# A change to a kernel

A Trainium2 kernel in raw Bass. Each change is traced through the code before it is run; then its result is given, and at the end why.

## The inputs

From the reference program:

~~~python
D_MODEL = 1024
BATCH = 1
SEQ = 256
DEPTH = 2
HEAD_DIM = 64
ROPE_DIM = HEAD_DIM // 4
ROPE_THETA = 500000.0
NORM_EPS = 1e-6
NEG_INF = -1e30
FORCE_SCORE = 1e6
NSA_HEADS = 8
NSA_KV_GROUPS = 2
NSA_HPG = NSA_HEADS // NSA_KV_GROUPS
CMP_LEN = 32
CMP_STRIDE = 16
SLC_BLOCK = 64
SLC_TOPK = 16
WINDOW = 512
FOX_HEADS = 8
Q_BLOCK = 128
SLC_SUB = 32
NSA_Q = NSA_HEADS * HEAD_DIM
NSA_KV = NSA_KV_GROUPS * HEAD_DIM
NSA_GATES = 3 * NSA_HEADS
FOX_W = FOX_HEADS * HEAD_DIM
A_SPLITS = (NSA_Q, NSA_KV, NSA_KV, NSA_KV, NSA_KV, NSA_KV, NSA_KV, NSA_GATES, FOX_W, FOX_W, FOX_W, FOX_HEADS)
IN_A_WIDTH = sum(A_SPLITS)
MIX_A_WIDTH = NSA_Q + FOX_W
GLA_HEADS = 4
GLA_DK = D_MODEL // 2
GLA_DV = D_MODEL
GLA_DK_HEAD = GLA_DK // GLA_HEADS
GLA_DV_HEAD = GLA_DV // GLA_HEADS
GLA_RANK = 16
GLA_TAU = 16.0
GLA_CHUNK = 64
C_SPLITS = (GLA_DK, GLA_DK, GLA_DV, GLA_DV, GLA_RANK)
IN_C_WIDTH = sum(C_SPLITS)
D_FF = ((8 * D_MODEL // 3 + 127) // 128) * 128
N_EXPERTS = 8
TOP_K = 2
~~~

The reference program's inputs, by name, type and shape:

~~~text
x: float32 [1, 256, 1024]
a_norm: float32 [1, 1024]
a_w_in: float32 [1, 1024, 2848]
a_q_norm: float32 [1, 64]
a_k_norm: float32 [1, 64]
a_pe_k: float32 [1, 32, 64]
a_pe_v: float32 [1, 32, 64]
a_cmp_k_w1: float32 [1, 2048, 64]
a_cmp_k_w2: float32 [1, 64, 64]
a_cmp_v_w1: float32 [1, 2048, 64]
a_cmp_v_w2: float32 [1, 64, 64]
a_gate_bias: float32 [1, 24]
a_fox_q_norm: float32 [1, 64]
a_fox_k_norm: float32 [1, 64]
a_fox_f_bias: float32 [1, 8]
a_w_out: float32 [1, 1024, 1024]
f_norm: float32 [1, 1024]
f_w_gate: float32 [1, 1024, 2816]
f_w_up: float32 [1, 1024, 2816]
f_w_down: float32 [1, 2816, 1024]
c_norm: float32 [1, 1024]
c_w_in: float32 [1, 1024, 3088]
c_w_a2: float32 [1, 16, 512]
c_b_a: float32 [1, 512]
c_o_norm: float32 [1, 256]
c_w_out: float32 [1, 1024, 1024]
m_norm: float32 [1, 1024]
m_router: float32 [1, 1024, 8]
m_w_gate: float32 [1, 8, 1024, 2816]
m_w_up: float32 [1, 8, 1024, 2816]
m_w_down: float32 [1, 8, 2816, 1024]
~~~

## The kernel

This version passes the check below. Parts that the changes do not touch are left out, as marked.

~~~python
from contextlib import ExitStack
import concourse.bass as bass
import numpy as np
from concourse import mybir
F32 = mybir.dt.float32
F32R = mybir.dt.float32r
BF16 = mybir.dt.bfloat16
I32 = mybir.dt.int32
U32 = mybir.dt.uint32
ALU = mybir.AluOpType
ACT = mybir.ActivationFunctionType
AX = mybir.AxisListType
P = 128
SEQ, DM = 256, 1024
NT = SEQ // P
NK = DM // P
HD = 64
NH = 8
NG = 2
# ... lines 20 to 24 left out
NCH = DFF // CH
BLK = 512
# ... lines 27 to 29 left out
NE = 8
CAP = 128
SCATTER, TURN, GATHER = 2, 4, 6
OVER_ROUNDS = 3
GH = 4
GB = 8
# ... lines 36 to 63 left out
R_QN, R_KN, R_FQ, R_FK, R_ON, R_GB, R_FB = 0, 64, 128, 192, 256, 512, 536
# ... lines 65 to 110 left out
def trunk(nc, x_d, w_d, const_d, mask_d, small_d, comp_d, wa2_d, out_d, stop=99):
    ctx = ExitStack()
    with ctx:
# ... lines 114 to 121 left out
        hn = sb("hn", [P, NT, DM])
# ... lines 123 to 127 left out
        msk = msk_bits[:, :].bitcast(BF16)
# ... lines 129 to 134 left out
        oss = sb("oss", [P, NT * GH])
        ors = sb("ors", [P, NT * GH])
# ... lines 137 to 139 left out
        arena = arena_ctx.enter_context(nc.sbuf_tensor("arena", [P, ARENA], F32))
# ... lines 141 to 158 left out
        mident = msk[:, 1024:1024 + P]
        bank = [ctx.enter_context(nc.psum_tensor(f"bank{i}", [P, 512], F32)) for i in range(8)]
# ... lines 161 to 163 left out
        proj = [proj4[:, i, :, :] for i in (5, 0, 2, 3, 4, 1)]
        qT = c0(NH * SEQ).rearrange("p (h n) -> p h n", h=NH)
# ... lines 166 to 174 left out
        pbuf = arena[:, scr0:scr0 + 1024].rearrange("p (b n) -> p b n", b=2)
        ptb = arena[:, scr0 + 1024:scr0 + 2048].rearrange("p (b n) -> p b n", b=2)
        tmpo = arena[:, scr0 + 2048:scr0 + 2560]
        sq = hn[:, :, :].rearrange("p t n -> p (t n)")
        faug = arena[:, scr0:scr0 + 2 * NT * NH * 66].rearrange("p (w t h n) -> p w t h n", w=2, t=NT, h=NH)
# ... lines 180 to 208 left out
        att, atmp = kt[:, 0, :, :], kt[:, 1, :, :]
# ... lines 210 to 250 left out
        over = cf(2 * NE).rearrange("p (w n) -> p w n", w=2)
# ... lines 252 to 265 left out
        S = {n: sem(n) for n in NAMES}
# ... lines 267 to 274 left out
        AU = len(att_units)
# ... lines 276 to 296 left out
        def _(sp):
# ... lines 298 to 302 left out
            for dst, src in ((cst[:, :], const_d[:, :]), (sml[:, :], small_d[:, :])):
                sp.dma_start(dst, src).then_inc(S["const_in"], 16)
            for u in range(3):
                fetch(u)
            for dst, src in ((arena[:, scr0:scr0 + 2176], comp_d[:, :]), (msk_bits[:, :], mask_d[:, :]),
                             (wa2[:, :], wa2_d[:, :])):
                sp.dma_start(dst, src).then_inc(S["late_in"], 16)
# ... lines 310 to 349 left out
        def _(pool):
            chain = [0]
            def link(ins):
                chain[0] += 1
                ins.then_inc(S["pool_chain"], 1)
                pool.wait_ge(S["pool_chain"], chain[0])
            def inv_root(out, in_, width, n, done):
                r = in_.shape[0]
                link(nc.gpsimd.tensor_scalar(in_, in_, 1.0 / width, EPS, ALU.mult, ALU.add))
                nc.gpsimd.tensor_tensor(out, in_, mhalf[0:r, 0:n], ALU.pow).then_inc(S[done], 1)
            link(nc.gpsimd.memset(mhalf[:], -0.5))
            def norm(n):
                pool.wait_ge(S["ss"], NT * (n + 1))
                inv_root(rstd[:], ss[:], DM, NT, "rstd")
            norm(0)
            for i, n in enumerate((8, 16, 16, 16)):
                pool.wait_ge(S["head_ss"], i + 1)
                inv_root(hrs[:, i, 0:n], hss[:, i, 0:n], HD, n, "head_rstd")
                if i == 1:
                    pool.wait_ge(S["kcmp_ss"], 1)
                    inv_root(hrs[0:30, 4, 0:1], hss[0:30, 4, 0:1], HD, 1, "kcmp_rstd")
            if stop >= 3:
                norm(1)
            if stop >= 4:
                norm(2)
                pool.wait_ge(S["x_ready"], 8)
# ... lines 376 to 383 stand in the diff
        def _(pe):
            mm = nc.tensor.matmul
            def mm3(out_, a_hi, a_lo, b_hi, b_lo, start, stop):
                mm(out_, a_hi, b_hi, start=start, stop=False)
                mm(out_, a_hi, b_lo, start=False, stop=False)
                return mm(out_, a_lo, b_hi, start=False, stop=stop)
            def transposes(src, ready):
                for i in range(4):
                    half, t = i // 2, i % 2
                    ready(i)
                    for j in range(4):
                        k = half * 4 + j
                        last = nc.tensor.transpose(bank[i][:, j * P:(j + 1) * P], src[:, t, k * P:(k + 1) * P], ident)
                    last.then_inc(S["hT_psum"], 1)
# ... lines 398 to 400 left out
            def small_products(g, parts, dst):
                for k in range(NK):
                    turned_k(g, k)
                    w = parts[:, k, :, :].rearrange("p w n -> p (w n)")
                    mm(dst, w, hT_hi[:, k, :], start=(k == 0), stop=False)
                    last = mm(dst, w, hT_lo[:, k, :], start=False, stop=(k == NK - 1))
# ... lines 407 to 426 left out
            def in_group(cg):
                if cg >= 2:
                    pe.wait_ge(S["proj"], 2 * (cg - 1))
# ... lines 430 to 433 left out
            pe.wait_ge(S["proj"], 2)
# ... lines 435 to 448 left out
            pe.wait_ge(S["head_done"], 1)
            pe.wait_ge(S["kc"], 4)
            for t in range(NT):
# ... lines 452 to 454 left out
                last.then_inc(S["headT_psum"], 1)
# ... lines 456 to 471 left out
            pe.wait_ge(S["head_done"], 2)
            pe.wait_ge(S["vbd"], 1)
            pe.wait_ge(S["kcmpT"], 1)
            for i in range(4):
                t, half = i // 2, i % 2
                if i < 2:
                    pe.wait_ge(S["headT"], i + 1)
                for j in range(4):
                    h = half * 4 + j
                    last = nc.tensor.transpose(bank[i][0:HD, j * P:(j + 1) * P],
                                               proj[2][:, t, h * HD:(h + 1) * HD], ident)
                last.then_inc(S["headT_psum"], 1)
            pe.wait_ge(S["headT"], 3)
            pe.wait_ge(S["fox_lf"], 1)
            mm(bank[0][:, 0:8], tri, fz[:, 4, 0:8], start=True, stop=True)
            mm(bank[0][:, 8:16], ones, fz[:, 4, 0:8], start=True, stop=False)
            mm(bank[0][:, 8:16], tri, fz[:, 4, 8:16], start=False, stop=True).then_inc(S["cum"], 1)
            pe.wait_ge(S["proj"], 12)
            pe.wait_ge(S["headT"], 6)
            for t in range(NT):
                for h in range(NH):
                    g = h // 4
                    last = mm(bank[6][:, t * P + h * 16:t * P + h * 16 + NCMP], qT[0:HD, h, t * P:(t + 1) * P],
# ... lines 495 to 497 left out
            for i in range(8):
                w, t, half = i // 4, i // 2 % 2, i % 2
                if i % 4 == 0:
                    pe.wait_ge(S["head_done"], 3 + w)
                if i >= 4:
                    pe.wait_ge(S["foxT"], i - 3)
                for j in range(4):
                    h = half * 4 + j
                    last = nc.tensor.transpose(bank[i % 4][0:66, j * P:(j + 1) * P], faug[:, w, t, h, :], ident)
# ... lines 507 to 512 left out
            for t in range(NT):
                mm(bank[4 + t][:, :], pcT[:, t, :], vbd, start=True, stop=True).then_inc(S["cmp_o"], 1)
# ... lines 515 to 530 stand in the diff
                if u >= 2:
                    pe.wait_ge(S["probsT"], u - 1)
                for j in range(4):
                    last = nc.tensor.transpose(bank[2 + u % 2][:, j * P:(j + 1) * P],
                                               pbuf[:, u % 2, j * P:(j + 1) * P], ident)
                last.then_inc(S["probsT_psum"], 1)
            def pv(u):
# ... lines 538 to 542 left out
                for j in range(n):
                    h = h0 + j
                    for kt_ in range(t + 1):
                        if br < 2:
                            v = proj[1][:, kt_, br * P + (h // 4) * HD:br * P + (h // 4 + 1) * HD]
                        else:
                            v = proj[5][:, kt_, h * HD:(h + 1) * HD]
                        m = j * (t + 1) + kt_
                        last = mm(bank[4 + sq_ % 2][:, h * HD:(h + 1) * HD], ptb[:, u % 2, m * P:(m + 1) * P], v,
                                  start=(kt_ == 0), stop=(kt_ == t))
# ... lines 553 to 561 stand in the diff
            pv(AU - 1)
            transposes(hn, lambda i: pe.wait_ge(S["o_done"], 8))
# ... lines 564 to 621 left out
            transposes(hn, lambda i: pe.wait_ge(S["hn"], i % 2 + 1))
# ... lines 623 to 649 left out
            def diagonal(t):
                pe.wait_ge(S["prod"], GB * (t + 1))
                for s_ in range(GB):
                    last = mm(bank[t][:, :], cst[:, C_SEL + GB - s_:C_SEL + GB - s_ + P], prod[:, s_, :],
                              start=(s_ == 0), stop=(s_ == GB - 1))
                last.then_inc(S["diag"], 1)
            def cross(t):
                if t:
                    pe.wait_ge(S["att"], t)
                for h in range(GH):
                    hs = slice(h * P, (h + 1) * P)
                    for i in range(1, NGE):
                        at = h * P + i * GE
                        mm(bank[2][:, at:at + GE], kt[:, i - 1, t, hs], qt[:, 0, t, at:at + GE], start=True, stop=True)
                    for j in range(1, GE // GB):
                        inner = slice(j * GB, (j + 1) * GB)
                        last = mm(bank[3][:, hs].rearrange("p (b r) -> p b r", r=GE)[:, :, inner],
                                  kt[:, NGE - 2 + j, t, hs],
                                  qt[:, 1, t, hs].rearrange("p (b r) -> p b r", r=GE)[:, :, inner],
                                  start=True, stop=True)
                last.then_inc(S["cross"], 1)
            pe.wait_ge(S["gla_vr"], 4)
            diagonal(0)
            group(U_C_IN, 5, (6, 7))
# ... lines 674 to 690 stand in the diff
                              start=True, stop=(t == 0))
                    if t == 1:
                        last = mm(o, far[:, h * P:(h + 1) * P], gv[:, 0, h * 256:(h + 1) * 256],
# ... lines 694 to 700 stand in the diff
                return
            transposes(x, lambda i: pe.wait_ge(S["x_ready"], 8 + i + 1))
            small_products(5, sw_router, bank[4][0:16, 0:SEQ]).then_inc(S["logitsT_psum"], 1)
            pe.wait_ge(S["logitsT"], 1)
            for t in range(NT):
                last = mm(bank[4][:, SEQ + t * 8:SEQ + t * 8 + 8], hact[0:16, 0, t * P:(t + 1) * P],
# ... lines 707 to 709 left out
            mm(bank[1][:, 0:8], tri, picked[:, 0, :], start=True, stop=True)
            mm(bank[1][:, 8:16], ones, picked[:, 0, :], start=True, stop=False)
            mm(bank[1][:, 8:16], tri, picked[:, 1, :], start=False, stop=True)
            mm(bank[1][:, 16:24], ones, picked[:, 0, :], start=True, stop=False)
            mm(bank[1][:, 16:24], ones, picked[:, 1, :], start=False, stop=True).then_inc(S["rank"], 1)
            def gather_rows(e):
                pe.wait_ge(S["disp"], e + 2)
                for half in range(2):
                    c = slice(half * BLK, (half + 1) * BLK)
                    for t in range(NT):
                        mm(bank[6 + half][:, :], disp[:, t, :], hn_hi[:, t, c], start=(t == 0), stop=False)
                        last = mm(bank[6 + half][:, :], disp[:, t, :], hn_lo[:, t, c], start=False, stop=(t == NT - 1))
                    last.then_inc(S["rows_psum"], 1)
            def gather(e, half):
# ... lines 724 to 726 left out
                for j in range(4):
                    c = slice((half * 4 + j) * P, (half * 4 + j + 1) * P)
                    last = nc.tensor.transpose(bank[3][:, j * P:(j + 1) * P], hn[:, 0, c], ident)
# ... lines 730 to 741 left out
            def expert(e, base, par, fresh=False, drain=False, second=False):
# ... lines 743 to 761 left out
                def m_down(c):
# ... lines 763 to 766 left out
                    first, final = c in (0,), c % NCH == NCH - 1
# ... lines 768 to 821 left out
        def _(act):
            A = nc.scalar.activation
            def norm(n):
                for t in range(NT):
# ... lines 826 to 829 left out
                    A(hn[:, t, :], x[:, t, :], ACT.Square, accum_out=ss[:, t:t + 1]).then_inc(S["ss"], 1)
            def split(u):
                act.wait_ge(s_loaded[u % RAW], 16 * (u // RAW + 1))
                if u >= SPLIT:
                    act.wait_ge(S["units_used"], u - SPLIT + 1)
                nc.scalar.copy(whi[:, u % SPLIT, :, :], raw[:, u % RAW, :, :]).then_inc(S["w_hi"], 1)
            def turned(g, gained=True):
                for i in range(4):
                    half, t = i // 2, i % 2
                    if gained:
                        act.wait_ge(S["tmp"], TMP[g] + i + 1)
                        src = esc[:, i % 2, :]
                    else:
                        act.wait_ge(S["hT_psum"], 4 * g + i + 1)
                        src = bank[i][:, :]
                    nc.scalar.copy(hT_hi[:, half * 4:half * 4 + 4, t * P:(t + 1) * P],
                                   src.rearrange("p (k n) -> p k n", k=4)).then_inc(S["hT_hi"], 1)
# ... lines 847 to 851 left out
            for parts, src in small_weights:
                nc.scalar.copy(parts[:, :, 0, :], src).then_inc(S["sw_hi"], 1)
            act.wait_ge(S["rstd"], 1)
            for cg in range(A_IN_CG):
# ... lines 856 to 858 left out
                for t in range(NT):
                    A(proj[cg][:, t, 0:w], bank[4 + 2 * (cg % 2) + t][:, 0:w], ACT.Copy, scale=rstd[:, t:t + 1])\
                      .then_inc(S["proj"], 1)
                if cg < A_IN_CG - 1:
                    split(2 * cg + 5)
                if cg == 2:
                    act.wait_ge(S["hid_in"], 1)
                    A(gel[0:HD, 1, 0:60], gel[0:HD, 2, 0:60], ACT.Tanh, scale=0.7978845608028654).then_inc(S["tanh"], 1)
                    act.wait_ge(S["gate_z"], 1)
                    A(gat, gat, ACT.Exp, scale=-1.0).then_inc(S["gate_e"], 1)
                    act.wait_ge(S["fox_z"], 1)
# ... lines 870 to 875 stand in the diff
                w, t, half = i // 4, i // 2 % 2, i % 2
                act.wait_ge(S["foxT_psum"], i + 1)
                dst = (fqT, fkT)[w]
                nc.scalar.copy(dst[0:66, half * 4:half * 4 + 4, t * P:(t + 1) * P],
                               bank[i % 4][0:66, :].rearrange("p (h n) -> p h n", h=4)).then_inc(S["foxT"], 1)
            for u in range(AU):
                br, t, h0, n = att_units[u]
                kw = (t + 1) * P
                act.wait_ge(S["rowmax"], u + 1)
# ... lines 885 to 891 stand in the diff
            turned(1, False)
            if stop < 2:
# ... lines 894 to 903 left out
            for i, (c, t) in enumerate(steps):
# ... lines 905 to 910 left out
                A(sg[:, i % 2, :], bank[i % 2][:, 0:CH], ACT.Silu, scale=rstd[:, t:t + 1]).then_inc(S["silu"], 1)
                if t:
                    split(freed + 3)
                if i >= 1:
                    act.wait_ge(S["h2T_psum"], i)
                    nc.scalar.copy(h2_hi[:, (i - 1) % 2, :], bank[2][:, 0:CH]).then_inc(S["h2_hi"], 1)
# ... lines 917 to 919 left out
            nc.scalar.copy(h2_hi[:, (n_steps - 1) % 2, :], bank[2][:, 0:CH]).then_inc(S["h2_hi"], 1)
# ... lines 921 to 926 left out
            nc.scalar.copy(a1T[0:32, :], bank[6][0:32, 0:SEQ]).then_inc(S["a1_sb"], 1)
            split(U_C_IN + 3)
            act.wait_ge(S["units_used"], U_C_IN + 2)
            for h in range(GH):
                A(gq[:, :, h * P:(h + 1) * P], bank[h][:, 0:SEQ].rearrange("p (t n) -> p t n", t=NT), ACT.Copy,
# ... lines 932 to 934 left out
            A(ge, ge, ACT.Exp, scale=-1.0).then_inc(S["act_chain"], 1)
            act.wait_ge(S["act_chain"], 2)
            A(ge, ge, ACT.Ln, bias=1.0).then_inc(S["soft"], 1)
            split(U_C_IN + 5)
            act.wait_ge(S["units_used"], U_C_IN + 4)
            for h in range(GH):
                nc.scalar.copy(gk[:, :, h * P:(h + 1) * P], bank[4 + h][:, 0:SEQ].rearrange("p (t n) -> p t n", t=NT))\
                  .then_inc(S["gla_qk"], 1)
            split(U_C_IN + 6)
            def vr(cg):
                act.wait_ge(S["units_used"], U_C_IN + 2 * (cg + 1))
                half = cg % 2
                for t in range(NT):
                    dst = (gv if cg < 4 else gr)[:, t, half * BLK:(half + 1) * BLK]
                    b = bank[(0, 2, 4, 6)[cg - 2] + t]
                    if cg == 4 and t == 0:
                        act.wait_ge(S["cross"], NT)
                    A(dst, b[:, :], ACT.Copy if cg < 4 else ACT.Silu).then_inc(S["gla_vr"], 1)
# ... lines 953 to 966 stand in the diff
                qv = q_view(i)
                A(qv, qv, ACT.Exp).then_inc(S["q_exp"], 1)
            for i in range(NED):
                act.wait_ge(S["k_arg"], i + 1)
                kv = k_view(i)
# ... lines 972 to 981 stand in the diff
            nc.scalar.copy(far, bank[0][:, :]).then_inc(S["far_sb"], 1)
            act.wait_ge(S["prod"], NT * GB)
            for i in range(NT * GH):
                act.wait_ge(S["gla_o"], i // 2 + 1)
                if i >= 2:
                    act.wait_ge(S["gla_ss"], i - 1)
                b = bank[GLA_BANKS[i // 2]]
                A(esc[:, i % 2, 0:256], b[:, i % 2 * 256:(i % 2 + 1) * 256], ACT.Square,
                  accum_out=oss[:, i:i + 1]).then_inc(S["gla_ss"], 1)
# ... lines 991 to 998 left out
            for t in range(NT):
                A(hn_hi[:, t, :], x[:, t, :], ACT.Copy, scale=rstd[:, t:t + 1]).then_inc(S["hn_hi"], 1)
            split(U_MOE + 2)
            act.wait_ge(S["gap"], 1)
            A(ee, ee, ACT.Exp).then_inc(S["gap_exp"], 1)
            def gathered_rows(e):
                for half in range(2):
                    act.wait_ge(S["rows_psum"], (e + 1) * 2 + (half + 1))
                    nc.scalar.copy(hn[:, 0, half * BLK:(half + 1) * BLK], bank[6 + half][:, :]).then_inc(S["rows"], 1)
            def gathered(e, par, half):
                act.wait_ge(S["xg_tmp"], (e + 1) * 2 + (half + 1))
                nc.scalar.copy(hT_hi[:, half * 4:half * 4 + 4, par * P:(par + 1) * P],
# ... lines 1011 to 1016 left out
            def expert(e, base, par, loads, fresh=False, drain=False, second=False):
                def split_unit(pos):
# ... lines 1019 to 1024 left out
                    nc.scalar.copy(whi[:, u % SPLIT, :, :], raw[:, u % RAW, :, :]).then_inc(S["w_hi"], 1)
                def hidden_turned(c):
                    act.wait_ge(S["m_h2T_psum"], e * NCH + (c + 1))
                    nc.scalar.copy(h2_hi[:, (par + c) % 2, :], bank[2][:, 0:CH]).then_inc(S["m_h2_hi"], 1)
# ... lines 1029 to 1034 left out
                for c in range(NCH):
# ... lines 1036 to 1039 left out
                    A(sg[:, (par + c) % 2, :], bank[(par + c) % 2][:, 0:CH], ACT.Silu).then_inc(S["m_silu"], 1)
# ... lines 1041 to 1072 left out
        def _(dve):
            V = nc.vector
            chain = [0]
            def link(ins):
                chain[0] += 1
                ins.then_inc(S["dve_chain"], 1)
                dve.wait_ge(S["dve_chain"], chain[0])
# ... lines 1080 to 1084 left out
            def split(u):
                dve.wait_ge(S["w_hi"], u + 1)
                V.tensor_tensor(wlo[:, u % SPLIT, :, :], raw[:, u % RAW, :, :], whi[:, u % SPLIT, :, :].bitcast(F32),
                                ALU.subtract).then_inc(S["w_lo"], 1)
            def turned(g, gain=None):
                def lower(i):
# ... lines 1091 to 1093 left out
                    src = bank[i][:, :] if gain is None else esc[:, i % 2, :]
                    V.tensor_tensor(hT_lo[at], src.rearrange("p (k n) -> p k n", k=4), hT_hi[at].bitcast(F32),
                                    ALU.subtract).then_inc(S["hT"], 1)
                for i in range(4):
                    half = i // 2
                    dve.wait_ge(S["hT_psum"], 4 * g + i + 1)
                    if gain is not None:
                        if i >= 2:
                            lower(i - 2)
                        gc = R_NORM + NK * gain + 4 * half
# ... lines 1104 to 1110 left out
                if gain is not None:
                    lower(2)
                    lower(3)
            def residual(u0):
                for cg in range(2):
                    for j in ((3, 4), (5,))[cg]:
                        if u0 + j < LIMITS[stop]:
                            split(u0 + j)
                    dve.wait_ge(S["units_used"], u0 + 2 * (cg + 1))
# ... lines 1120 to 1132 stand in the diff
                g1 = bc(bc(sml[:, gain:gain + HD], 1, nh), 1, NT)
                return V.tensor_tensor(dst, s3, g1, ALU.mult)
            def rope(v, tab, nh, ra, rb):
                link(V.tensor_tensor(ra, v[:, :, :, 0:16], bc(tab[:, :, 0:16], 2, nh), ALU.mult))
                V.tensor_tensor(rb[:, :, :, 0:8], v[:, :, :, 8:16], bc(tab[:, :, 16:24], 2, nh), ALU.mult)
                link(V.tensor_tensor(rb[:, :, :, 8:16], v[:, :, :, 0:8], bc(tab[:, :, 24:32], 2, nh), ALU.mult))
                return V.tensor_tensor(v[:, :, :, 0:16], ra, rb, ALU.add)
            def four(buf, nh):
                return buf[:, 0:NT * nh * 16].rearrange("p (t h d) -> p t h d", t=NT, h=nh)
# ... lines 1142 to 1146 left out
            for parts, src in small_weights:
                V.tensor_tensor(parts[:, :, 1, :], src, parts[:, :, 0, :].bitcast(F32), ALU.subtract)\
                 .then_inc(S["sw_lo"], 1)
            for v in range(2):
                dve.wait_ge(S["kc_psum"], v + 1)
                src = bank[v][0:HD, :].rearrange("p (g n) -> p g n", g=NG)
                V.tensor_copy(kc2[0:HD, v, :, :], src).then_inc(S["kc"], 1)
                V.tensor_copy(kc2[HD:P, v, :, 0:SEQ - 1], src[:, :, 1:SEQ]).then_inc(S["kc"], 1)
            dve.wait_ge(S["kc"], 4)
            for v in range(2):
                for g in range(NG):
                    first = kc2[:, v, g, :].rearrange("p (m j w) -> p j m w", j=8, w=2)[:, :, :, 0]
                    pe_ = sml[:, R_PE + 16 * v:R_PE + 16 * (v + 1)]
# ... lines 1160 to 1169 stand in the diff
            V.tensor_tensor(gat.rearrange("p (t n) -> p t n", t=NT), proj[1][:, :, 256:280],
                            bc(sml[:, R_GB:R_GB + 24], 1, NT), ALU.add).then_inc(S["gate_z"], 1)
            link(V.tensor_tensor(fz[:, 0, :].rearrange("p (t n) -> p t n", t=NT), proj[1][:, :, 280:288],
# ... lines 1173 to 1184 left out
            for t in range(NT):
                dve.wait_ge(S["headT_psum"], t + 1)
                V.tensor_copy(keyT[0:HD, :, t * P:(t + 1) * P], bank[t][0:HD, :].rearrange("p (h n) -> p h n", h=4))\
                 .then_inc(S["headT"], 1)
            split(9)
            dve.wait_ge(S["tanh"], 1)
            link(V.tensor_scalar(gel[0:HD, 1, 0:60], gel[0:HD, 1, 0:60], 0.5, 0.5, ALU.mult, ALU.add))
# ... lines 1192 to 1199 stand in the diff
            link(V.tensor_copy(kcm[0:30, 0, :], bank[3][0:30, 0:HD]))
            link(V.tensor_tensor(kcm[0:30, 1, :], kcm[0:30, 0, :], kcm[0:30, 0, :], ALU.mult))
            V.tensor_reduce(hss[0:30, 4, 0:1], kcm[0:30, 1, :], AX.X, ALU.add).then_inc(S["kcmp_ss"], 1)
            rope(qa, tab, NH, four(rA, NH), four(rB, NH)).then_inc(S["head_done"], 1)
            split(11)
            dve.wait_ge(S["kcmp_rstd"], 1)
            link(V.scalar_tensor_tensor(kcm[0:30, 3, :], kcm[0:30, 0, :], hrs[0:30, 4, 0:1], sml[0:30, R_KN:R_KN + HD],
# ... lines 1207 to 1209 left out
            dve.wait_ge(S["head_done"], 2)
            link(V.tensor_tensor(rA[0:30, 0:16], kv[:, 0:16], ct[:, 0:16], ALU.mult))
# ... lines 1212 to 1241 stand in the diff
            V.tensor_scalar(faug[:, 1, :, :, HD + 1:HD + 2], cum, -HD ** 0.5, None, ALU.mult).then_inc(S["aug"], 1)
            dve.wait_ge(S["cmp_s"], 1)
            s16 = sc.rearrange("p t (h n) -> p t h n", h=NH)
# ... lines 1245 to 1248 left out
            link(V.tensor_tensor(s15, bank[6][:, 0:2 * P].rearrange("p (t h n) -> p t h n", t=NT, h=NH)[:, :, :, 0:NCMP],
                                 bc(bias, 2, NH), ALU.add))
            m3 = mc.rearrange("p (t h) -> p t h", t=NT)
            link(V.tensor_reduce(m3, s15, AX.X, ALU.max))
            V.tensor_tensor(s15, s15, bc(m3, 3, NCMP), ALU.subtract).then_inc(S["cmp_d"], 1)
            dve.wait_ge(S["cmp_e"], 1)
            link(V.tensor_reduce(sumc.rearrange("p (t h) -> p t h", t=NT), s15, AX.X, ALU.add))
            V.tensor_tensor(s16, s16, bc(cm01, 2, NH), ALU.mult).then_inc(S["cmp_p"], 1)
            link(V.reciprocal(sumc, sumc))
            g4 = gat.rearrange("p (t h w) -> p t h w", t=NT, h=NH)
# ... lines 1259 to 1264 left out
            def heads(ap):
                return ap.rearrange("p (h d) -> p h d", h=NH)
# ... lines 1267 to 1269 left out
                                ALU.mult).then_inc(S["o_done"], 1)
            def rowmax(u):
# ... lines 1272 to 1278 stand in the diff
                dve.wait_ge(S["pv"], ends_seq[q] + 1)
                o = heads(bank[4 + q % 2][:, :])
# ... lines 1281 to 1284 left out
                    return
                link(V.tensor_tensor(fac[:, q, :], fac[:, q, :], g4[:, t, :, br + 1], ALU.mult))
# ... lines 1287 to 1295 stand in the diff
                V.tensor_copy(ptb[:, u % 2, :], bank[2 + u % 2][:, :]).then_inc(S["probsT"], 1)
                if u - 1 in ends_seq:
# ... lines 1298 to 1334 left out
            for t in range(NT):
                V.tensor_scalar(hn[:, t, :], x[:, t, :], rstd[:, t:t + 1], None, ALU.mult).then_inc(S["hn"], 1)
# ... lines 1337 to 1384 left out
            def diag_arg(d):
                t, s_ = d // GB, d % GB
                b3 = gb[:, t, :].rearrange("p (m r) -> p m r", r=GB)
                q3 = gq[:, t, :].rearrange("p (m r) -> p m r", r=GB)
                k3 = gk[:, t, :].rearrange("p (m r) -> p m r", r=GB)
                w = GB - s_
                e3 = esc[:, d % 2, 0:64 * w].rearrange("p (m r) -> p m r", r=w)
                if d >= 2:
                    dve.wait_ge(S["prod"], d - 1)
                V.tensor_tensor(e3, b3[:, :, s_:GB], b3[:, :, s_:s_ + 1].to_broadcast([P, 64, w]), ALU.subtract)\
                 .then_inc(S["diag_arg"], 1)
                p3 = prod[:, s_, :].rearrange("p (m r) -> p m r", r=GB)
                chain[0] += 1
                V.tensor_tensor(p3[:, :, s_:GB], q3[:, :, s_:GB], k3[:, :, s_:s_ + 1].to_broadcast([P, 64, w]), ALU.mult)\
                 .then_inc(S["dve_chain"], 1)
                return chain[0]
            def diag_mul(d, tag):
                s_ = d % GB
                w = GB - s_
                e3 = esc[:, d % 2, 0:64 * w].rearrange("p (m r) -> p m r", r=w)
                p3 = prod[:, s_, :].rearrange("p (m r) -> p m r", r=GB)
                dve.wait_ge(S["diag_exp"], d + 1)
                dve.wait_ge(S["dve_chain"], tag)
                V.tensor_tensor(p3[:, :, s_:GB], p3[:, :, s_:GB], e3, ALU.mult).then_inc(S["prod"], 1)
            def take_att(t):
                def view(a_, width, lo):
                    return a_.rearrange("p (g n) -> p g n", n=width)[:, :, lo:width]
                dve.wait_ge(S["diag"], t + 1)
                link(V.tensor_tensor(view(att[:, t, :], P, 0), view(bank[t][:, :], P, 0), bc(mbd, 1, GH), ALU.mult))
                m4 = mbe.rearrange("p (b r) -> p b r", r=GE)[:, :, GB:GE].unsqueeze(1).to_broadcast([P, GH, NGE, GE - GB])
                def inner(a_):
                    return a_.rearrange("p (h b r) -> p h b r", h=GH, r=GE)[:, :, :, GB:GE]
                V.tensor_tensor(inner(atmp[:, t, :]), inner(bank[3][:, :]), m4, ALU.mult).then_inc(S["dve_chain"], 1)
                chain[0] += 1
                link(V.tensor_tensor(view(att[:, t, :], P, GE), view(att[:, t, :], P, GE), view(bank[2][:, :], P, GE),
# ... lines 1420 to 1438 stand in the diff
            k_arg(1)
            for i in range(NED):
                if i + 2 < NED:
                    k_arg(i + 2)
                if i < 2:
                    dve.wait_ge(S["q_exp"], i + 1)
                    width = (GE, GB)[i]
# ... lines 1446 to 1448 left out
                        last.then_inc(S["qt"], 1)
# ... lines 1450 to 1461 stand in the diff
            dve.wait_ge(S["cross"], 2)
            take_att(1)
# ... lines 1464 to 1472 stand in the diff
                 .then_inc(S["mixed"], 1)
            turned(4)
            residual(U_C_OUT)
            if stop < 5:
# ... lines 1477 to 1488 stand in the diff
                                     ALU.mult))
# ... lines 1490 to 1504 left out
            for t in range(NT):
# ... lines 1506 to 1511 stand in the diff
            link(V.tensor_scalar(slot[:, :, 0:8], slot[:, :, 0:8], -1.0, None, ALU.add))
            def overflow():
                R = OVER_ROUNDS
                link(V.tensor_scalar(over[:, 0, :], bank[1][:, 16:24], float(CAP), None, ALU.is_gt))
                link(V.tensor_tensor_scan(over[:, 1, :], ones[:, 0:8], over[:, 0, :], 0.0, ALU.mult, ALU.add))
                V.tensor_copy(ovf[:, 0:1], over[:, 1, 7:8])
                link(V.tensor_tensor(osel, bc(over[:, 1, :], 1, R), bc(iota[:, 1:R + 1], 2, NE), ALU.is_equal))
                link(V.tensor_tensor(osel, osel, bc(over[:, 0, :], 1, R), ALU.mult))
                for col in (slot, gate):
                    link(V.tensor_tensor(ovt, bc(col[:, :, 0:NE], 2, R), bc(osel, 1, NT), ALU.mult))
                    link(V.tensor_reduce(col[:, :, NE:NE + R], ovt, AX.X, ALU.add))
                link(V.tensor_scalar(slot[:, :, NE:NE + R], slot[:, :, NE:NE + R], -float(CAP), None, ALU.add))
                link(V.tensor_tensor(osel, osel, bc(iota[:, 0:NE], 1, R), ALU.mult))
                link(V.tensor_reduce(ovf[:, 1:1 + R], osel, AX.X, ALU.add))
                V.tensor_copy(ovi[:, :], ovf[0:1, :]).then_inc(S["route"], 1)
# ... lines 1527 to 1598 left out
                    scattered(e, range(4))
            prepare(-1)
# ... lines 1601 to 1609 stand in the diff
                expert(e + 1, U_MOE + 2 * EXP_UNITS, 0)
            expert(NE - 1, U_MOE + (NE - 1) * EXP_UNITS, 1, drain=True)
# ... lines 1612 to 1616 left out
def pack_blocks(w, order=None):
# ... lines 1618 to 1629 left out
def consumed():
    order = [(0, b) for b in range(8)]
    for c in range(1, NCH):
        order += [(c, b) for b in range(8)] + [(c - 1, b) for b in range(8, 12)]
    order += [(NCH - 1, b) for b in range(8, 12)]
    return np.array([o[0] for o in order]), np.array([o[1] for o in order])
def layout(inp):
# ... lines 1637 to 1639 left out
    qa, kc, vc, ksl, vsl, kwn, vwn, ga, qb, kb, vb, fb = np.split(w, cut, axis=1)
    first = pack_blocks(np.concatenate([kc, vc, ksl, kwn], axis=1))
# ... lines 1642 to 1651 left out
    for e in range(NE):
# ... lines 1653 to 1655 left out
        for i, first in enumerate((at, at + 1, at + 8)):
            stream[first:first + EXP_UNITS:CHUNK_UNITS] = units[:, i]
    small = np.zeros((P, R_END), np.float32)
    for at, name in ((R_QN, "a_q_norm"), (R_KN, "a_k_norm"), (R_FQ, "a_fox_q_norm"), (R_FK, "a_fox_k_norm"),
# ... lines 1660 to 1664 left out
    small[:, R_BA:R_BA + GH] = a(inp["c_b_a"])[0].reshape(GH, P).T
# ... lines 1666 to 1675 left out
ARENA = 15616
TMP = {0: 0, 2: 4, 3: 8, 5: 12}
# ... lines 1678 to 1684 stand in the diff
    from concourse.bass_utils import run_bass_kernel_spmd
    nc = bacc.Bacc("TRN2", target_bir_lowering=False, num_devices=1)
# ... lines 1687 to 1694 left out
~~~

## The check

Each version is built for the chip and then run in the instruction-level simulator with its race detector on. The run must end, and the outputs must be finite and agree with the reference within bounds. A version can fail by a data race, a semaphore race, a deadlock, NaN or inf, wrong values, a read of memory that it has not written, or a refusal by the build. The simulator fills memory that was never written with NaN and refuses most reads of bytes that still belong to an earlier tile.

## Change 1, to the kernel above

~~~diff
--- before.py
+++ after.py
@@ -376,8 +376,9 @@
                 nc.gpsimd.memset(kt, 0.0).then_inc(S["kt_zero"], 1)
                 pool.wait_ge(S["decay"], 1)
                 nc.gpsimd.memset(prod, 0.0).then_inc(S["prod_zero"], 1)
-                pool.wait_ge(S["gla_ss"], NT * GH)
-                inv_root(ors[:], oss[:], 256, NT * GH, "gla_rstd")
+                for t in range(NT):
+                    pool.wait_ge(S["gla_ss"], GH * (t + 1))
+                    inv_root(ors[:, t * GH:(t + 1) * GH], oss[:, t * GH:(t + 1) * GH], 256, GH, "gla_rstd")
             if stop >= 5:
                 norm(3)
         @block.tensor
@@ -515,16 +516,17 @@
             def qk(u):
                 br, t, h0, n = att_units[u]
                 kw = (t + 1) * P
-                if u >= 2:
-                    pe.wait_ge(S["probs"], u - 1)
-                mm(bank[u % 2][:, :], mident, msk[:, 512 * t:512 * t + 512], start=True, stop=False)
+                b = bank[SCORE_BANKS[u % 3]]
+                if u >= 3:
+                    pe.wait_ge(S["probs"], u - 2)
+                mm(b[:, :], mident, msk[:, 512 * t:512 * t + 512], start=True, stop=False)
                 for j in range(n):
                     h = h0 + j
                     if br < 2:
                         q, k = qT[0:HD, h, t * P:(t + 1) * P], keyT[0:HD, br * 2 + h // 4, 0:kw]
                     else:
                         q, k = fqT[0:66, h, t * P:(t + 1) * P], fkT[0:66, h, 0:kw]
-                    last = mm(bank[u % 2][:, j * kw:(j + 1) * kw], q, k, start=False, stop=(j == n - 1))
+                    last = mm(b[:, j * kw:(j + 1) * kw], q, k, start=False, stop=(j == n - 1))
                 last.then_inc(S["scores"], 1)
             def turn(u):
                 pe.wait_ge(S["probs"], u + 1)
@@ -553,9 +555,10 @@
                 last.then_inc(S["pv"], 1)
             pe.wait_ge(S["foxT"], 8)
             qk(0)
+            qk(1)
             for u in range(AU):
-                if u + 1 < AU:
-                    qk(u + 1)
+                if u + 2 < AU:
+                    qk(u + 2)
                 turn(u)
                 if u >= 1:
                     pv(u - 1)
@@ -674,17 +677,18 @@
             pe.wait_ge(S["kt"], 1)
             pe.wait_ge(S["qt"], 1)
             cross(0)
+            cross(1)
             diagonal(1)
-            cross(1)
             pe.wait_ge(S["far_ops"], 1)
             for h in range(GH):
                 last = mm(bank[0][:, h * P:(h + 1) * P], kbar[:, h * P:(h + 1) * P], qbar[:, h * P:(h + 1) * P],
                           start=True, stop=True)
             last.then_inc(S["far_psum"], 1)
             pe.wait_ge(S["gla_vr"], 8)
-            pe.wait_ge(S["att"], 2)
-            pe.wait_ge(S["far_sb"], 1)
             for t in range(NT):
+                pe.wait_ge(S["att"], t + 1)
+                if t:
+                    pe.wait_ge(S["far_sb"], 1)
                 for h in range(GH):
                     o = bank[GLA_BANKS[2 * t + h // 2]][:, h % 2 * 256:(h % 2 + 1) * 256]
                     last = mm(o, att[:, t, h * P:(h + 1) * P], gv[:, t, h * 256:(h + 1) * 256],
@@ -694,7 +698,7 @@
                                   start=False, stop=True)
                     if h % 2:
                         last.then_inc(S["gla_o"], 1)
-            transposes(hn, lambda i: pe.wait_ge(S["mixed"], NT * GH))
+            transposes(hn, lambda i: pe.wait_ge(S["mixed"], GH * (i % 2 + 1)))
             group(U_C_OUT, 0, (4, 5), turn=4)
             group(U_C_OUT, 1, (6, 7))
             if stop < 5:
@@ -870,6 +874,11 @@
                     A(fz[:, 2, :], fz[:, 1, :], ACT.Exp, scale=-1.0).then_inc(S["act_chain"], 1)
                     act.wait_ge(S["act_chain"], 1)
                     A(fz[:, 3, :], fz[:, 2, :], ACT.Ln, bias=1.0).then_inc(S["fox_l"], 1)
+            for i in range(4):
+                t, half = i // 2, i % 2
+                act.wait_ge(S["headT_psum"], 3 + i)
+                nc.scalar.copy(qT[0:HD, half * 4:half * 4 + 4, t * P:(t + 1) * P],
+                               bank[i][0:HD, :].rearrange("p (h n) -> p h n", h=4)).then_inc(S["headT"], 1)
             act.wait_ge(S["cmp_d"], 1)
             A(sc, sc, ACT.Exp, scale=HD ** -0.5).then_inc(S["cmp_e"], 1)
             for i in range(8):
@@ -885,7 +894,7 @@
                 if u >= 2:
                     act.wait_ge(S["probsT_psum"], u - 1)
                 for j in range(n):
-                    last = A(pbuf[:, u % 2, j * kw:(j + 1) * kw], bank[u % 2][:, j * kw:(j + 1) * kw], ACT.Exp,
+                    last = A(pbuf[:, u % 2, j * kw:(j + 1) * kw], bank[SCORE_BANKS[u % 3]][:, j * kw:(j + 1) * kw], ACT.Exp,
                              scale=HD ** -0.5, bias=negm[:, seq_of(u), h0 + j:h0 + j + 1],
                              accum_out=sums[:, seq_of(u), h0 + j:h0 + j + 1])
                 last.then_inc(S["probs"], 1)
@@ -953,14 +962,14 @@
             split(U_C_IN + 7)
             split(U_C_IN + 8)
             vr(2)
-            def diagonals(t):
-                for d in range(GB * t, GB * (t + 1)):
+            def diagonals(first, last):
+                for d in range(first, last):
                     act.wait_ge(S["diag_arg"], d + 1)
                     e_ = esc[:, d % 2, 0:(GB - d % GB) * 64]
                     A(e_, e_, ACT.Exp).then_inc(S["diag_exp"], 1)
                     if d in DIAG_SPLITS:
                         split(U_C_IN + DIAG_SPLITS[d])
-            diagonals(0)
+            diagonals(0, GB)
             vr(3)
             for i in range(2):
                 act.wait_ge(S["q_arg"], i + 1)
@@ -972,10 +981,11 @@
                 A(kv, kv, ACT.Exp).then_inc(S["k_exp"], 1)
                 if i in CROSS_SPLITS:
                     split(U_C_IN + CROSS_SPLITS[i])
-            diagonals(1)
+            diagonals(GB, GB + FAR_AT)
             act.wait_ge(S["far_arg"], 1)
             A(kbar, kbar, ACT.Exp).then_inc(S["far_exp"], 1)
             A(qbar, gb[:, 1, :], ACT.Exp).then_inc(S["far_exp"], 1)
+            diagonals(GB + FAR_AT, 2 * GB)
             vr(4)
             vr(5)
             act.wait_ge(S["far_psum"], 1)
@@ -1120,13 +1130,16 @@
                     for t in range(NT):
                         xs = x[:, t, cg * BLK:(cg + 1) * BLK]
                         V.tensor_tensor(xs, xs, bank[4 + 2 * cg + t][:, :], ALU.add).then_inc(S["x_ready"], 1)
-            def head_norm(src, nh, which, gain, dst, order):
+            def head_squares(src, nh, which, order):
                 n = NT * nh
                 dve.wait_ge(S["head_done"], order - 1)
                 s3 = sq[:, 0:n * HD].rearrange("p (r d) -> p r d", d=HD).rearrange("p (t h) d -> p t h d", t=NT)
                 link(V.tensor_tensor(s3, src, src, ALU.mult))
                 V.tensor_reduce(hss[:, which, 0:n], sq[:, 0:n * HD].rearrange("p (r d) -> p r d", d=HD), AX.X, ALU.add)\
                  .then_inc(S["head_ss"], 1)
+            def head_scale(src, nh, which, gain, dst, order):
+                n = NT * nh
+                s3 = sq[:, 0:n * HD].rearrange("p (r d) -> p r d", d=HD).rearrange("p (t h) d -> p t h d", t=NT)
                 dve.wait_ge(S["head_rstd"], order)
                 r3 = hrs[:, which, 0:n].rearrange("p (t h) -> p t h", t=NT)
                 link(V.tensor_tensor(s3, src, bc(r3, 3, HD), ALU.mult))
@@ -1160,10 +1173,11 @@
                     V.tensor_tensor(blkT[:, v, 0:8, g, :], first[:, :, 0:NCMP], bc(pe_[:, 0:8], 2, NCMP), ALU.add)
                     V.tensor_tensor(blkT[:, v, 8:16, g, :], first[:, :, 1:NCMP + 1], bc(pe_[:, 8:16], 2, NCMP),
                                     ALU.add).then_inc(S["blk"], 1)
-            split(6)
             tab = cst[:, C_ROPE:C_ROPE + 64].rearrange("p (t n) -> p t n", t=NT)
             keys = proj[0][:, :, 256:512].rearrange("p t (h d) -> p t h d", h=4)
-            link(head_norm(keys, 4, 0, R_KN, keys, 1))
+            head_squares(keys, 4, 0, 1)
+            split(6)
+            link(head_scale(keys, 4, 0, R_KN, keys, 1))
             split(7)
             rope(keys, tab, 4, four(rA, 4), four(rB, 4)).then_inc(S["head_done"], 1)
             dve.wait_ge(S["proj"], 4)
@@ -1192,8 +1206,9 @@
             V.tensor_tensor(gel[0:HD, 3, 0:60], gel[0:HD, 1, 0:60], xh, ALU.mult).then_inc(S["gelu"], 1)
             dve.wait_ge(S["proj"], 6)
             qa = proj[2][:, :, :].rearrange("p t (h d) -> p t h d", h=NH)
-            link(head_norm(qa, NH, 1, R_QN, qa, 2))
+            head_squares(qa, NH, 1, 2)
             split(10)
+            link(head_scale(qa, NH, 1, R_QN, qa, 2))
             dve.wait_ge(S["cmp2"], 1)
             V.tensor_copy(vcmp[0:NCMP, :, :], bank[3][0:NCMP, HD:3 * HD].rearrange("p (g d) -> p g d", g=NG))\
              .then_inc(S["cmp2_sb"], 1)
@@ -1212,30 +1227,31 @@
             V.tensor_tensor(rB[0:30, 0:8], kv[:, 8:16], ct[:, 16:24], ALU.mult)
             link(V.tensor_tensor(rB[0:30, 8:16], kv[:, 0:8], ct[:, 24:32], ALU.mult))
             V.tensor_tensor(kv[:, 0:16], rA[0:30, 0:16], rB[0:30, 0:16], ALU.add).then_inc(S["kcmp"], 1)
+            def fox(w):
+                return proj[3 + w][:, :, :].rearrange("p t (h d) -> p t h d", h=NH)
+            def fox_scale(w):
+                head_scale(fox(w), NH, 2 + w, (R_FQ, R_FK)[w], faug[:, w, :, :, 0:HD], 3 + w).then_inc(S["head_done"], 1)
+                V.memset(faug[:, w, :, :, HD + 1 - w:HD + 2 - w], 1.0)
+            dve.wait_ge(S["proj"], 8)
+            head_squares(fox(0), NH, 2, 3)
             split(12)
             dve.wait_ge(S["vrep"], 1)
             V.tensor_tensor(vbd.rearrange("p (h d) -> p h d", h=NH), bc(bank[2][:, 0:HD], 1, NH),
                             bc(cst[:, C_HMASK:C_HMASK + 8], 2, HD), ALU.mult).then_inc(S["vbd"], 1)
             dve.wait_ge(S["kcmpT_psum"], 1)
             V.tensor_copy(kcmpT[0:HD, 0:30], bank[3][0:HD, 256:286]).then_inc(S["kcmpT"], 1)
-            split(13)
-            split(14)
-            for i in range(4):
-                t, half = i // 2, i % 2
-                dve.wait_ge(S["headT_psum"], 3 + i)
-                V.tensor_copy(qT[0:HD, half * 4:half * 4 + 4, t * P:(t + 1) * P],
-                              bank[i][0:HD, :].rearrange("p (h n) -> p h n", h=4)).then_inc(S["headT"], 1)
+            fox_scale(0)
+            dve.wait_ge(S["proj"], 10)
+            head_squares(fox(1), NH, 3, 4)
             dve.wait_ge(S["fox_l"], 1)
             V.scalar_tensor_tensor(fz[:, 4, :], fz[:, 0, :], 0.0, fz[:, 3, :], ALU.min, ALU.subtract)\
              .then_inc(S["fox_lf"], 1)
             dve.wait_ge(S["gate_e"], 1)
             link(V.tensor_scalar(gat, gat, 1.0, None, ALU.add))
             link(V.reciprocal(gat, gat))
-            for w, gain in ((0, R_FQ), (1, R_FK)):
-                dve.wait_ge(S["proj"], 8 + 2 * w)
-                src = proj[3 + w][:, :, :].rearrange("p t (h d) -> p t h d", h=NH)
-                head_norm(src, NH, 2 + w, gain, faug[:, w, :, :, 0:HD], 3 + w).then_inc(S["head_done"], 1)
-                V.memset(faug[:, w, :, :, HD + 1 - w:HD + 2 - w], 1.0)
+            split(13)
+            fox_scale(1)
+            split(14)
             dve.wait_ge(S["cum"], 1)
             cum = bank[0][:, 0:16].rearrange("p (t h) -> p t h", t=NT).unsqueeze(3)
             V.tensor_scalar(faug[:, 0, :, :, HD:HD + 1], cum, HD ** 0.5, None, ALU.mult)
@@ -1272,7 +1288,7 @@
                 br, t, h0, n = att_units[u]
                 dve.wait_ge(S["scores"], u + 1)
                 m = negm[:, seq_of(u), h0:h0 + n]
-                link(V.tensor_reduce(m, bank[u % 2][:, :].rearrange("p (h n) -> p h n", h=n), AX.X, ALU.max))
+                link(V.tensor_reduce(m, bank[SCORE_BANKS[u % 3]][:, :].rearrange("p (h n) -> p h n", h=n), AX.X, ALU.max))
                 V.tensor_scalar(m, m, -HD ** -0.5, None, ALU.mult).then_inc(S["rowmax"], 1)
             def take(q):
                 br, t = q // NT, q % NT
@@ -1287,9 +1303,10 @@
                 link(V.tensor_tensor(heads(tmpo), o, bc(fac[:, q, :], 2, HD), ALU.mult))
                 V.tensor_tensor(oacc[:, t, 0:512], oacc[:, t, 0:512], tmpo, ALU.add).then_inc(S["o_done"], 1)
             rowmax(0)
+            rowmax(1)
             for u in range(AU):
-                if u + 1 < AU:
-                    rowmax(u + 1)
+                if u + 2 < AU:
+                    rowmax(u + 2)
                 dve.wait_ge(S["probsT_psum"], u + 1)
                 if u >= 2:
                     dve.wait_ge(S["pv"], u - 1)
@@ -1420,19 +1437,16 @@
                                      ALU.add))
                 V.tensor_tensor(view(att[:, t, :], GE, GB), view(att[:, t, :], GE, GB), view(atmp[:, t, :], GE, GB),
                                 ALU.add).then_inc(S["att"], 1)
-            def diagonals(t):
-                if t == 0:
-                    dve.wait_ge(S["prod_zero"], 1)
-                else:
-                    dve.wait_ge(S["diag"], t)
-                tag = diag_arg(GB * t)
-                for d in range(GB * t, GB * (t + 1)):
-                    nxt = diag_arg(d + 1) if d + 1 < GB * (t + 1) else None
+            def diagonals(first, last):
+                tag = diag_arg(first)
+                for d in range(first, last):
+                    nxt = diag_arg(d + 1) if d + 1 < last else None
                     diag_mul(d, tag)
                     if d in DIAG_SPLITS:
                         split(U_C_IN + DIAG_SPLITS[d])
                     tag = nxt
-            diagonals(0)
+            dve.wait_ge(S["prod_zero"], 1)
+            diagonals(0, GB)
             q_arg(0)
             q_arg(1)
             k_arg(0)
@@ -1450,12 +1464,14 @@
                 k_mul(i)
                 if i in CROSS_SPLITS:
                     split(U_C_IN + CROSS_SPLITS[i])
-            diagonals(1)
+            dve.wait_ge(S["diag"], 1)
+            diagonals(GB, GB + FAR_AT)
             dve.wait_ge(S["cross"], 1)
+            take_att(0)
             V.tensor_tensor(kbar.rearrange("p (h n) -> p h n", h=GH),
                             gb[:, 0, :].rearrange("p (h n) -> p h n", h=GH)[:, :, P - 1:P].to_broadcast([P, GH, P]),
                             gb[:, 0, :].rearrange("p (h n) -> p h n", h=GH), ALU.subtract).then_inc(S["far_arg"], 1)
-            take_att(0)
+            diagonals(GB + FAR_AT, 2 * GB)
             dve.wait_ge(S["far_exp"], 2)
             V.tensor_tensor(kbar, kbar, gk[:, 0, :], ALU.mult)
             V.tensor_tensor(qbar, qbar, gq[:, 1, :], ALU.mult).then_inc(S["far_ops"], 1)
@@ -1464,9 +1480,10 @@
             dve.wait_ge(S["gla_vr"], 8)
             r4 = gr.rearrange("p t (h d) -> p t h d", h=GH)
             link(V.tensor_tensor(r4, r4, bc(bc(sml[:, R_ON:R_ON + 256], 1, GH), 1, NT), ALU.mult))
-            dve.wait_ge(S["gla_rstd"], 1)
             for i in range(NT * GH):
                 t, h = i // GH, i % GH
+                dve.wait_ge(S["gla_rstd"], t + 1)
+                dve.wait_ge(S["gla_o"], 3 + h // 2)
                 b = bank[GLA_BANKS[i // 2]]
                 V.scalar_tensor_tensor(hn[:, t, h * 256:(h + 1) * 256], b[:, i % 2 * 256:(i % 2 + 1) * 256],
                                        ors[:, i:i + 1], gr[:, t, h * 256:(h + 1) * 256], ALU.mult, ALU.mult)\
@@ -1477,12 +1494,13 @@
                 return
             turned(5, 3)
             dve.wait_ge(S["rstd"], 4)
-            for t in range(NT):
+            def tokens_lower(t):
                 dve.wait_ge(S["hn_hi"], t + 1)
                 V.scalar_tensor_tensor(hn_lo[:, t, :], x[:, t, :], rstd[:, t:t + 1], hn_hi[:, t, :].bitcast(F32),
                                        ALU.mult, ALU.subtract).then_inc(S["hn_lo"], 1)
             dve.wait_ge(S["logitsT_psum"], 1)
             V.tensor_copy(hact[0:16, 0, :], bank[4][0:16, 0:SEQ]).then_inc(S["logitsT"], 1)
+            tokens_lower(0)
             dve.wait_ge(S["logits"], 1)
             for t in range(NT):
                 link(V.tensor_scalar(lg[:, t, :], bank[4][:, SEQ + 8 * t:SEQ + 8 * t + 8], rstd[:, t:t + 1], None,
@@ -1506,6 +1524,7 @@
                 link(V.tensor_scalar(gate[:, t, 0:8], oh[:, 0, t, :], w12[:, t, 0:1], None, ALU.mult))
                 link(V.scalar_tensor_tensor(gate[:, t, 0:8], oh[:, 1, t, :], w12[:, t, 1:2], gate[:, t, 0:8],
                                             ALU.mult, ALU.add))
+            tokens_lower(1)
             dve.wait_ge(S["rank"], 1)
             dve.wait_ge(S["picked"], 1)
             link(V.tensor_tensor(slot[:, :, 0:8], bank[1][:, 0:16].rearrange("p (t n) -> p t n", t=NT), picked, ALU.mult))
@@ -1601,9 +1620,9 @@
             split(U_MOE + 2)
             gathered(-1, 0)
             gathered_lower(-1, 0, 0)
-            overflow()
             gathered(-1, 1)
             gathered_lower(-1, 0, 1)
+            overflow()
             expert(0, U_MOE, 0, fresh=True)
             with dve.Fori(1, NE - 1, 2) as e:
                 expert(e, U_MOE + EXP_UNITS, 1)
@@ -1678,7 +1697,9 @@
 CROSS_SPLITS = {1: 11, 4: 12}
 DIAG_SPLITS = {1: 9, 4: 10, 9: 13, 13: 14}
 CONST_DMAS = 2
+FAR_AT = 4
 GLA_BANKS = (5, 6, 7, 0)
+SCORE_BANKS = (0, 1, 6)
 LIMITS = {1: U_A_OUT + 4, 2: U_FFN + 3, 3: U_C_IN + 3, 4: U_MOE, 5: U_END}
 def kernel(**inputs):
     import concourse.bacc as bacc
~~~

### Trace

1. The diff, in order.
- Pool: one `inv_root` over 8 columns of `oss`/`ors` becomes two over 4, with `gla_ss` 4 and 8 and `gla_rstd` 1 and 2.
- PE `qk`: score banks 0, 1 become 0, 1, 6, with the wait on `probs` at u-2; `qk` runs two units ahead.
- PE linear attention: `cross(1)` moves before `diagonal(1)`; the waits on `att` and `far_sb` move into the t loop.
- PE: the wait of `transposes(hn, ...)` goes from `mixed` 8 to 4 or 8.
- ACT: takes over four `qT` copies from DVE, incrementing `headT`; reads the new score bank; `diagonals` is split at 12.
- DVE: `head_norm` is cut in two and its work reordered; `rowmax` runs two ahead; `diagonals`, `take_att(0)` and `far_arg` are reordered; the final scaling waits `gla_rstd` t+1 and `gla_o` 3 + h//2; `tokens_lower` and `overflow` move.
- Constants `FAR_AT = 4`, `SCORE_BANKS`.

2. `headT` now has two writers. Could PE's `headT` >= i+1 be met by ACT before DVE's second key copy? PE first waits `head_done` 2, `vbd` 1 and `kcmpT` 1. DVE issues both `keyT` copies before `rope(qa...)` and `vbd`. The Trainium skill gives VectorE a strict FIFO queue, so `headT` is already 2 when PE passes `vbd`. Later, 3 implies ACT's bank 0 copy and 6 all four. ACT waits `headT_psum` 3..6, which follow the two key transposes. No false satisfaction.

3. Does ACT stall there for ever? It needs PE's four query transposes, which need DVE's `head_done` 2, `vbd`, `kcmpT`. DVE reaches those using splits 10, 11, 12, whose high halves ACT issues within the `cg` loop ahead of the new copies. `fox_l` and `gate_e` are issued at cg 2, also ahead. `cum` needs `headT` 3 and `fox_lf`; DVE makes `fox_lf` before waiting `cum`. No cycle.

4. `head_squares(fox(0), ..., 3)` waits `head_done` 2 and writes `sq`; `fox_scale(0)` raises it to 3; `head_squares(fox(1), ..., 4)` waits 3 before reusing `sq`. `head_rstd` 3 and 4 come from Pool in the same order as `head_ss`. For keys, `split(6)` sits between squares and scale and touches only weight buffers. Closed by those waits.

5. Score banks. u=0: bank 0; u=1: bank 1; u=2: bank 6; u=3: bank 0 after `probs` 1, when ACT has read unit 0, and its `rowmax` preceded that. A middle trip, u=7, uses bank 1 after `probs` 5, meaning unit 4, which also used bank 1. At the end, `u + 2 < AU` stops both engines together. Bank 6 held compressed scores: DVE's read in `s15` precedes `cmp_d`, ACT waits `cmp_d` before its `foxT` copies, and PE waits `foxT` 8. DVE's `rowmax(u+2)` needs `scores` u+3; PE issues `qk(u+2)` before `turn(u)`, and `qk(u+2)` needs `probs` u, which does not depend on `rowmax(u+2)`. No deadlock.

6. `cross(1)` waits `att` 1. DVE reaches `take_att(0)` after `prod` for d=8..11, needing `diag` 1 and `cross` 1, both from PE instructions already issued. ACT runs d=8..11 before `far_arg`, then d=12..15, matching DVE. `diag_arg(12)` waits `prod` 11, so its `esc` slot (d=10) is free. `diagonal(1)` waits `prod` 16 and follows. `vr(4)` waits `cross` 2, available earlier than before. The order holds.

7. Output products: t=0 goes to banks `GLA_BANKS[0]`, `[1]` = 5, 6; t=1 to 7 and 0. `far_sb` is awaited at t=1 before bank 0 is rewritten, so the early t=0 work does not touch ACT's source. Pool's two `inv_root` calls use `gla_ss` 4 then 8; ACT's squares go in i order, so `ors[:, 0:4]` is made from complete sums.

8. The scaling. Each i waits `gla_rstd` t+1 and `gla_o` 3 + h//2. i=0..3 read banks 5, 5, 6, 6; i=4..7 read 7, 7, 0, 0. `mixed` becomes 4 after i=3, at which point i=2 and 3 had required `gla_o` 4. Thus at `mixed` = 4 all PE output products may be complete.

9. Now `transposes(hn, lambda i: pe.wait_ge(S["mixed"], GH * (i % 2 + 1)))`. The body writes `bank[i][:, j * P:(j + 1) * P]` for i=0..3. For i=0 the wait is `mixed` >= 4 and the source is `hn[:, 0, 0:512]`, which is ready. Is the destination, bank 0, free? Bank 0 is `GLA_BANKS[3]`, the t=1, heads 2 and 3 output. Its readers are ACT's squares i=6, 7 and DVE's `scalar_tensor_tensor` i=6, 7. DVE's readings increment `mixed` to 7 and 8; i=4 first waits `gla_rstd` 2, which requires all eight squares. None of this is implied by `mixed` >= 4.

10. Might another wait hold PE? The body has only `ready(i)`, four transposes and the increment of `hT_psum`; PE's previous waits are `att` 2 and `far_sb` 1, and neither follows the reads of bank 0. With the former wait at 8, both DVE's reads and, through `gla_rstd`, ACT's squares were ordered ahead of the write. Now PE can write all 512 columns of bank 0 while DVE has i=4..7 left. The Trainium skill's PSUM page says a TensorE write and another engine's read in one bank and quadrant collide, whatever the bytes. i=1 into bank 1 waits 8, but comes after the damage.

11. Remaining places. `tokens_lower(0)` and `(1)` wait `hn_hi` 1 and 2 and follow the `rstd` 4 wait. `overflow` moves behind `gathered_lower`; its `route` increment still precedes `expert(0)` on DVE, and the consumers of `route` are left out.

12. Forecast: the unordered pair is PE's i=0 transpose writing bank 0 against DVE's reads i=6, 7 (and ACT's squares possibly still running). DVE must still run i=4 and 5 after `mixed` 4, while PE is free. Overwritten values would follow, but the race detector should meet the access pair first.

Verdict before the run: it fails with a data race (chance of passing: 4 in 100).

### Result

The version failed with a data race.

~~~text
PsumBankConflict: PSUM bank conflict (core 0): PE WRITE(bank0) and the earlier Activation READ(bank0) both use PSUM bank 0, partitions 0-31, and nothing orders them: the earlier instruction is Activation instruction #263 and engine PE is only synchronized with Activation instructions through #259.
Prior Instruction I-6815 : ACT Activation wait:S[gla_ss]>=6 out=[dt.float32@esc_set+512:[[1024, 128], [1, 256]], dt.float32@oss_set+7:[[8, 128], [1, 1]]] in=[dt.float32@bank0_set+256:[[512, 128], [1, 256]], 0, 1, 0] func=ActivationFunctionType.Square  update:S[gla_ss]++1
Current Instruction I-3048 :  PE Matmult wait:S[mixed]>=4 out=[dt.float32@bank0_set:[[512, 128], [1, 128]]] in=[dt.float32@cst_set:[[1336, 128], [1, 128]], dt.float32@hn_set:[[2048, 128], [1, 128]]] start_tensor_calc=True stop_tensor_calc=True is_transpose=True tile_size=(128, 128) tile_position=(0, 0) 
~~~

## Trying a fix

Steps 9 and 10 found it. `mixed` >= 4 implies only `gla_ss` 4, the square behind #259. Instruction #263 reads `bank0_set+256` into `oss_set+7`: square i=7. Bank 4, free at `gla_vr` 8, keeps the early transpose. Likely the moved `overflow()` exposes its bank 1 read similarly.

~~~diff
--- before.py
+++ after.py
@@ -1532,5 +1532,4 @@
             def overflow():
                 R = OVER_ROUNDS
-                link(V.tensor_scalar(over[:, 0, :], bank[1][:, 16:24], float(CAP), None, ALU.is_gt))
                 link(V.tensor_tensor_scan(over[:, 1, :], ones[:, 0:8], over[:, 0, :], 0.0, ALU.mult, ALU.add))
                 V.tensor_copy(ovf[:, 0:1], over[:, 1, 7:8])
@@ -1621,4 +1620,5 @@
             gathered(-1, 0)
             gathered_lower(-1, 0, 0)
+            link(V.tensor_scalar(over[:, 0, :], bank[1][:, 16:24], float(CAP), None, ALU.is_gt))
             gathered(-1, 1)
             gathered_lower(-1, 0, 1)
@@ -1699,5 +1699,5 @@
 CONST_DMAS = 2
 FAR_AT = 4
-GLA_BANKS = (5, 6, 7, 0)
+GLA_BANKS = (5, 6, 7, 4)
 SCORE_BANKS = (0, 1, 6)
 LIMITS = {1: U_A_OUT + 4, 2: U_FFN + 3, 3: U_C_IN + 3, 4: U_MOE, 5: U_END}
~~~

With bank 4, the i=0 transpose meets only `far` and attention readers of bank 0, which `far_sb` and `att` 2 order. Output group (4, 5) follows `mixed` 8, hence all squares and scalings. The bank 1 read returns to its old place before the second `gathered_lower`, with one unchanged link. The risks are a left-out user of bank 4 and aliases among the other reordered work; neither is apparent in the printed lines. Chance of passing: 82 in 100.

The patched version passed the check.

The run confirms that bank 4 ends the reported conflict and that nothing else fails the check; the patched version was not run on a chip. The patch cures the fault and keeps the early transpose, giving up no overlap that the printed lines show. The first two hunks, which together take the bank 1 read back ahead of `gathered(-1, 1)`, rest on a guess at left-out PE lines. No run tested that move alone, so neither its need nor its effect is proven.

## Why change 1 failed

The deciding rule is that a PE write to a PSUM bank must be ordered after the earlier reads that other engines make in the same bank and quadrant, even at other columns; here the wait on `mixed` had to cover the destination bank as well as the source in `hn`, since no other wait did. The old wait, `NT * GH` = 8, did both: it needs every bank 0 product and, through `gla_rstd`, all squares.

A chip could give wrong results if the two accesses overlap: the Trainium skill's PSUM page says a TensorE write and a ScalarE read in one bank and quadrant at once raise a collision and spoil the read (not run).

The trace in hindsight. The forecast was right. Steps 8 to 10 decided it, and they hold. The result settles step 12's aside about ACT "possibly still running": the named pair is ACT's square i=7, while DVE's reads i=6 and 7 are also unordered but not named.

Step 3's claim about the high halves leans partly on left-out ACT lines. Step 11 leans on left-out consumers of `route`, and for the moved `overflow` it leaves the read of `bank[1][:, 16:24]` untested against later PE writes. The failing run does not settle that, and neither does the patched version, which makes that read earlier together with the bank change.

To carry over. When one wait for all results is split into per-tile counts, check what the old count protected for the destination bank as well as the source, including another engine's reads that it ordered only through a third engine.
